# A change to a kernel

A Trainium2 kernel in raw Bass. Each change is traced through the code before it is run; then its result is given, and at the end why.

## The inputs

From the reference program:

~~~python
D_MODEL = 2048
BATCH = 1
SEQ = 256
DEPTH = 1
GRID_W = 64
CTX_LEN = 256
HEAD_DIM = 128
N_Q_HEADS = 16
N_KV_HEADS = 4
Q_PER_KV = N_Q_HEADS // N_KV_HEADS
ATTN_WIDTH = N_Q_HEADS * HEAD_DIM
KV_WIDTH = N_KV_HEADS * HEAD_DIM
N_FOURIER_GROUPS = 4
FOURIER_GROUP_DIM = 256
FOURIER_WIDTH = N_FOURIER_GROUPS * FOURIER_GROUP_DIM
N_BRANCHES = 2
Q_END = ATTN_WIDTH
K_END = Q_END + KV_WIDTH
V_END = K_END + KV_WIDTH
F_END = V_END + FOURIER_WIDTH
IN_WIDTH = F_END + N_BRANCHES * D_MODEL
D_FF = 4 * D_MODEL
N_MOD = 6
Q_BLOCK = 128
ROPE_THETA = 10000.0
ROPE_AXIS_PAIRS = HEAD_DIM // 4
EPS = 1e-6
kernel_name = 'hybrid_gqa_fnet_adaln_prefix_block'
_drawn_inputs = setup_inputs
def setup_inputs(seed: int = 0) -> dict:
    key = jax.random.key(seed)
    ks = jax.random.split(key, 17)
    def nrm(k, shape, scale):
        return jax.random.normal(k, shape, dtype=jnp.float32) * scale
    return {
        'x': nrm(ks[0], (BATCH, SEQ, D_MODEL), 1.0),
        'c': nrm(ks[1], (BATCH, D_MODEL), 1.0),
        'ctx': nrm(ks[2], (BATCH, CTX_LEN, D_MODEL), 1.0),
        'c_ctx': nrm(ks[3], (D_MODEL,), 1.0),
        'w_ada': nrm(ks[4], (DEPTH, D_MODEL, N_MOD * D_MODEL), 0.5 * D_MODEL ** -0.5),
        'b_ada': nrm(ks[5], (DEPTH, N_MOD * D_MODEL), 0.02),
        'norm1_g': 1.0 + nrm(ks[6], (DEPTH, D_MODEL), 0.02),
        'w_in': nrm(ks[7], (DEPTH, D_MODEL, IN_WIDTH), D_MODEL ** -0.5),
        'q_norm_g': 1.0 + nrm(ks[8], (DEPTH, HEAD_DIM), 0.02),
        'k_norm_g': 1.0 + nrm(ks[9], (DEPTH, HEAD_DIM), 0.02),
        'w_attn_o': nrm(ks[10], (DEPTH, ATTN_WIDTH, D_MODEL), ATTN_WIDTH ** -0.5),
        'w_fourier': nrm(ks[11], (DEPTH, FOURIER_WIDTH, D_MODEL), FOURIER_WIDTH ** -0.5),
        'w_out': nrm(ks[12], (DEPTH, D_MODEL, D_MODEL), D_MODEL ** -0.5),
        'norm2_g': 1.0 + nrm(ks[13], (DEPTH, D_MODEL), 0.02),
        'w1': nrm(ks[14], (DEPTH, D_MODEL, D_FF), D_MODEL ** -0.5),
        'w2': nrm(ks[15], (DEPTH, D_FF, D_MODEL), D_FF ** -0.5),
        'final_norm_g': 1.0 + nrm(ks[16], (D_MODEL,), 0.02),
    }
def setup_inputs(seed=0):
    import zlib
    import numpy as np
    out = dict(_drawn_inputs(seed))
    spreads = {}
    factors = {'ctx': 6.324,
     'norm1_g': 8.0,
     'q_norm_g': 8.0,
     'k_norm_g': 8.0,
     'norm2_g': 5.904,
     'final_norm_g': 2.914}
    for name, (base, spread) in spreads.items():
        noise = np.random.default_rng([zlib.crc32(name.encode()), seed]).standard_normal(out[name].shape)
        drawn = base * np.exp(spread * noise) if base else spread * noise
        out[name] = jnp.asarray(drawn.astype(out[name].dtype))
    for name, factor in factors.items():
        out[name] = (out[name] * factor).astype(out[name].dtype)
    return out
~~~

## The kernel

This version passes the check below. Parts that the changes do not touch are left out, as marked.

~~~python
from contextlib import ExitStack
import numpy as np
import concourse.bass as bass
from concourse import mybir
F32 = mybir.dt.float32
F32R = mybir.dt.float32r
ALU = mybir.AluOpType
ACT = mybir.ActivationFunctionType
AX = mybir.AxisListType
P = 128
D = 2048
T = 256
TB = T // P
KT = D // P
HD = 128
NH = 16
NKV = 4
QPK = NH // NKV
DFF = 4 * D
FW = 1024
FG = 256
NE = FG // 2 + 1
NO = FG // 2 - 1
NC = 1024
HC = 512
EPS = 1e-6
SCALE = HD ** -0.5
K0, V0, FO0, GA0, GF0 = 2048, 2560, 3072, 4096, 6144
RAW = 8
SPL = 4
AHEAD = 2
AHEAD_MODS = 2
GROUPS = 4
QUARTERS = 4
KV = [kind + str(q) for q in range(QUARTERS) for kind in "KV"]
CHUNKS = [(name, 2) for name in KV]
CHUNKS += [("F", 16), ("Q0", 16), ("Q1", 16), ("GA0", 16), ("GA1", 16),
          ("GF0", 16), ("GF1", 16), ("A0", 16), ("B0", 8), ("A1", 16), ("B1", 8), ("O0", 16), ("O1", 16)]
CI = {name: i for i, (name, _) in enumerate(CHUNKS)}
MODS = [kind + str(q) for q in range(QUARTERS) for kind in "SC"]
TWO_BLOCKS = KV + MODS
MOD_BANK = {"S": 4, "C": 7}
KV_BEHIND = [20, 24, 28, 34, 36, 40, 44, 50, 52, 56, 64, 64, 64, 64, 64, 64]
KV_TILES = [(name, n) for name in KV for n in range(2)]
# ... lines 45 to 51 left out
MODS_END = 1 + max(m for m, (name, _) in enumerate(TILES) if name in MODS)
for _name, _n in CHUNKS[len(KV):]:
    TILES += [(_name, k) for k in range(_n)]
LAST = {name: m for m, (name, _) in enumerate(TILES)}
FIRST = {name: TILES.index((name, 0)) for name in LAST}
M1 = len(TILES)
N1 = DFF // NC
M2 = M1 + N1 * KT
N2 = DFF // P * (D // NC)
CI1 = len(CHUNKS)
SPLITS = [m for m, (name, _) in enumerate(TILES) if name not in MODS]
NTH = {m: n for n, m in enumerate(SPLITS)}
SLOT_OF = {m: n % SPL for m, n in NTH.items()}
BEFORE = {m: SPLITS[n - SPL] if n >= SPL else None for m, n in NTH.items()}
W1 = len(SPLITS)
KV_AT = SPLITS[:len(KV_TILES)]
SPLIT_AHEAD = 2
SPLIT_AT = {16: [KV_AT[0]], 18: [KV_AT[1]]}
# ... lines 70 to 74 left out
GATE_ENDS = [LAST[name] for name in ("GA0", "GA1", "GF0", "GF1")]
# ... lines 76 to 82 left out
ADA_COLS = [6, 7, 8, 9, 4, 5, 10, 11]
SPLIT_POS = {m: p for p, tiles in SPLIT_AT.items() for m in tiles}
FETCH_AT = {KV_AT[0]: 14.5, KV_AT[1]: 16.5} | {m: SPLIT_POS[m] + 0.5 for m in KV_AT[2:]}
FETCH = sorted(range(M1), key=lambda m: FETCH_AT.get(m, m))
STREAM = []
ADA_AT = {}
ADA_END = {}
def pace(m):
    name, k = TILES[m]
    if m <= MODS_END:
        return 0.0
    if name == "F" or name == "B1" or (name == "GA0" and k < 10):
        return 0.6
    if (name == "Q1" and k < 6) or (name == "O0" and k < 8):
        return 0.8
    return 1.0
PER_UNIT = 128.0 / sum(pace(m) for m in range(M1 - 5))
# ... lines 100 to 112 left out
STREAM_AT = {("M", m): i for i, (kind, m, _) in enumerate(STREAM) if kind == "M"}
def quarter_end(q):
    return LAST[f"C{q}"]
MODULATE = {quarter_end(q) + 2: 2 * q for q in range(QUARTERS)}
MODULATE |= {19: 1} | {FIRST[f"K{q}"]: 2 * q + 1 for q in range(1, QUARTERS)}
KV_OUT = {FIRST[f"V{q}"]: f"K{q}" for q in range(QUARTERS)}
KV_OUT |= {FIRST[f"K{q + 1}" if q + 1 < QUARTERS else "F"]: f"V{q}" for q in range(QUARTERS)}
TAB_LOAD, TAB_K = FIRST["S2"] + 4, FIRST["C2"] + 2
MOD_COLS = {LAST[name] + (3 if name[0] == "S" else 2 if name in ("C1", "C2") else 1): p for p, name in enumerate(MODS)}
MOD_ADD = {LAST[name] + (5 if name[0] == "S" else 2): p for p, name in enumerate(MODS)}
XTR = {2 + n: [("x", n)] for n in range(4)} | {6 + n: [("c", n), ("x", 4 + n)] for n in range(4)}
# ... lines 124 to 126 left out
FOUR_LO = {FIRST["Q0"] + 10 + g: g for g in range(4)}
K_SQUARES = {LAST[f"K{QUARTERS - 1}"] + 1 + t: t for t in range(4)}
K_ROPE = {FIRST["F"] + (0, 2, 5, 8)[t]: t for t in range(4)}
KTR = {FIRST["F"] + 11 + t: t for t in range(4)}
SQ_Q = {FIRST["Q0"] + 16 + g: (0, g) for g in range(4)} | {FIRST["Q1"] + 17 + 2 * g: (1, g) for g in range(4)}
ROPE_Q = {FIRST["Q0"] + 17 + g: (0, g) for g in range(4)} | {FIRST["Q1"] + 19 + 2 * g: (1, g) for g in range(4)}
QTR = {FIRST["Q0"] + 19 + g: (0, g) for g in range(4)} | {FIRST["Q1"] + 21 + 2 * g: (1, g) for g in range(4)}
UNITS = NH * TB
SLOT0 = FIRST["Q1"] + 8
SLOTS = {SLOT0 + 2 * u: u for u in range(UNITS + 3)}
OH = {SLOT0 + 2 * UNITS + 1 + g: g for g in range(4)}
OL = {SLOT0 + 2 * (UNITS + 2) + g: g for g in range(4)}
MTR = {FIRST["B0"] + 10 + g: (0, g) for g in range(4)} | {FIRST["O0"] + 1 + g: (1, g) for g in range(4)}
ROWS_FIRST = (0, 2, 1, 3)
LAST_BANKS = (0, 2, 4, 6, 1, 3, 5, 7)
POOL_ADDS = (1, 3, 5)
SQUARES2 = (0, 1, 2, 3, 4, 6, 5, 7)
XS_NOW = 3
XS_PARTS = [[(0, NC), (NC, D)], [(0, HC), (HC, NC), (NC, D)]]
G1_LOAD, G2_LOAD = FIRST["Q0"] + 24, FIRST["A0"] + 4
X_LOAD = {FIRST["B1"] + 4 + 4 * i: i for i in range(4)}
ADA_SUM = {m + 1: (jc, 0) for m, jc in ADA_END.items() if jc < 6} | {m + 6: (jc, 1) for m, jc in ADA_END.items() if jc in (4, 5)}
GATE2 = [("ada", jc, half) for jc in (6, 7) for half in range(2)]
MISC = [("vec", 0)]
# ... lines 151 to 168 left out
MISC_AT, _uses = {}, {4: 0, 5: 0, 6: 0, 7: 0}
# ... lines 170 to 182 left out
HI = [("f", g) for g in range(4)] + [("o", g) for g in range(4)]
HI += [("m", k) for k in MTR.values()] + [("xs", f) for f in (0, 1, 3, 5, 7, 9, 11, 13, 15)]
HI_AT = {key: i + 1 for i, key in enumerate(HI)}
def block_program(nc, x, c, ctx_, c_ctx, w_ada, b_ada, norm1_g, w_in, q_norm_g, k_norm_g,
                  w_attn_o, w_fourier, w_out, norm2_g, w1, w2, final_norm_g,
                  identity, pairs, dft, rope_c, rope_s, out):
    with ExitStack() as stack:
# ... lines 190 to 197 left out
        def place(name, shape, dt, region, skip=0):
            return nc.alloc_sbuf_tensor_at(name, shape, dt, offset=where[region] + skip)
        def little(name, shape, dt=F32):
            t = nc.alloc_sbuf_tensor_at(name, shape, dt, offset=small[0])
            n = 4
            for d in shape[1:]:
                n *= d
            small[0] += (n + 31) // 32 * 32
            return t
        raw = place("raw", [P, RAW, NC], F32, "raw")
        wh = place("wh", [P, SPL, NC], F32R, "wh")
        wl = place("wl", [P, SPL, NC], F32R, "wl")
# ... lines 210 to 214 left out
        cT = [place(f"cT{i}", [P, KT, T], F32R, "c", i * 16384) for i in range(2)]
        oS = [place("oS0", [P, KT, T], F32R, "q"), place("oS1", [P, KT, T], F32R, "kv")]
        mT = [place(f"mT{i}", [P, KT, T], F32R, "h", i * 16384) for i in range(2)]
        h2T = [place(f"h2T{i}", [P, KT, T], F32R, "h", i * 16384) for i in range(2)]
        yT = [place(f"yT{i}", [P, FW // P, T], F32R, "f", i * 8192) for i in range(2)]
        hidS = [place(f"hidS{i}", [P, 2, 2, T], F32R, "f", 8192 + i * 4096) for i in range(2)]
        xt = place("xt", [P, TB, D], F32, "x")
        ct = place("ct", [P, TB, D], F32, "kv")
# ... lines 223 to 246 left out
        hs = place("hs", [P, TB, NC], F32, "f")
        hmod2 = place("hmod2", [P, 2, 2, T], F32, "f", 8192)
        hid = place("hid", [P, DFF // P, T], F32, "x")
        g1row = place("g1row", [P, D], F32, "g1")
        dft_sb = place("dft_sb", [P, TB, 3 * FG], F32, "g1")
        ropeC = place("ropeC", [P, TB, HD], F32, "g1", TB * 3 * FG * 4)
        ropeS = place("ropeS", [P, TB, HD], F32, "g1", TB * (3 * FG + HD) * 4)
# ... lines 254 to 290 left out
        bank = [stack.enter_context(nc.psum_tensor(f"bank{i}", [P, HC], F32)) for i in range(8)]
        def hi_slot(m):
            return wh[:, SLOT_OF[m], :]
        def lo_slot(m):
            return wl[:, SLOT_OF[m], :]
        def wait_x2(eng, i):
            n = sum(j <= i for j in POOL_ADDS)
            if i in POOL_ADDS:
                eng.wait_ge(x2_pool, n)
            else:
                eng.wait_ge(x2_ready, i + 1 - n)
        def last_part(t_all, b):
            n, half, t = b // 4, b // 2 % 2, b % 2
            return t_all[:, t, n * NC + half * HC:n * NC + (half + 1) * HC]
        def sem(name):
            return stack.enter_context(nc.semaphore(name))
# ... lines 307 to 311 left out
        raw_full = [sem(f"raw_full{i}") for i in range(RAW)]
# ... lines 313 to 332 left out
        wl_done = sem("wl_done")
        gemm_done = sem("gemm_done")
        bank_full = sem("bank_full")
        bank_free = sem("bank_free")
        misc_full = {b: sem(f"misc_full{b}") for b in (5, 6, 7)}
        misc_free = {b: sem(f"misc_free{b}") for b in (5, 6, 7)}
# ... lines 339 to 361 left out
        h2_lo = sem("h2_lo")
        hT_full = sem("hT_full")
        hid_ready = sem("hid_ready")
        hs_hi = sem("hs_hi")
        hs_lo = sem("hs_lo")
        z_full = sem("z_full")
        gz_ready = sem("gz_ready")
# ... lines 369 to 372 left out
        block = stack.enter_context(nc.Block())
        def misc_wait_full(eng, key):
            b, n = MISC_AT[key]
            eng.wait_ge(misc_full[b], n + 1)
            return bank[b]
        def misc_wait_freed(eng, key):
            b, n = MISC_AT[key]
            eng.wait_ge(misc_free[b], n + 1)
        def wait_bank(eng, ci, last, b):
            if b < 3:
                eng.wait_ge(bank_full, 3 * ci + b + 1)
            else:
                eng.wait_ge(gemm_done, last + 1)
        @block.sync
        def _(sp):
            def slot_free(s):
                if s < RAW:
                    return
                kind, a, k = STREAM[s - RAW]
                if kind == "M" and TILES[a][0] in MODS:
                    sp.wait_ge(gemm_done, a + 1)
                elif kind == "M":
                    sp.wait_ge(wl_done, NTH[a] + 1)
                else:
                    sp.wait_ge(mac_step, a * KT + k + 1)
            def tile_source(m):
                name, k = TILES[m]
# ... lines 400 to 413 left out
            for n in range(4):
                t, source = ((xt, x), (ct, ctx_))[n // 2]
                sp.dma_start(t[:, n % 2, :], source[n % 2 * P:(n % 2 + 1) * P, :]).then_inc(tokens_in[n], 16)
            for s, (kind, a, k) in enumerate(STREAM):
                if kind == "M" and a == G1_LOAD:
                    b, n = MISC_AT["four2", 3]
                    sp.wait_ge(misc_full[b], n + 1)
                    sp.dma_start(g1row[:], b_ada[2 * D:3 * D].partition_broadcast(P)).then_inc(g1_in, 16)
                if kind == "M" and a == G2_LOAD:
                    sp.wait_ge(pv_done, UNITS)
                    sp.dma_start(g2row[:], b_ada[5 * D:6 * D].partition_broadcast(P)).then_inc(g2_in, 16)
                if kind == "M" and a in X_LOAD:
                    n, t = divmod(X_LOAD[a], TB)
                    sp.wait_ge(gemm_done, LAST["A1"] + 1)
                    sp.dma_start(x1[:, t, n * NC:(n + 1) * NC], x[t * P:(t + 1) * P, n * NC:(n + 1) * NC]).then_inc(xr_in, 16)
                slot_free(s)
                if kind == "M":
# ... lines 431 to 434 left out
                if kind == "M" and TILES[a][0] in TWO_BLOCKS:
                    dst = dst.rearrange("p (t n) -> p t n", t=2)
                sp.dma_start(dst, src).then_inc(raw_full[s % RAW], 16)
            def load_w1(i, k):
                s = S1 + k
                if isinstance(i, int) and i == 0 and k < RAW:
                    slot_free(s)
                else:
                    sp.wait_ge(wl_done, i * KT + (W1 + k - RAW + 1))
                sp.dma_start(raw[:, s % RAW, :], w1[k * P:(k + 1) * P, bass.ts(i, NC)])\
                    .then_inc(raw_full[s % RAW], 16)
            for k in range(KT):
                load_w1(0, k)
            with nc.sync.Fori(1, N1) as i:
                for k in range(KT):
                    load_w1(i, k)
            with nc.sync.Fori(0, N2 // 8) as g:
                for j in range(8):
                    sp.wait_ge(wl_done, g * 8 + (W2 + j - RAW + 1))
                    sp.dma_start(raw[:, (S1 + j) % RAW, :],
                                 w2[bass.ds(g * 512 + (j // 2) * P, P), (j % 2) * NC:(j % 2 + 1) * NC])\
                        .then_inc(raw_full[(S1 + j) % RAW], 16)
            sp.wait_ge(x1_ready, 8)
            sp.dma_start(fgrow[:], final_norm_g.partition_broadcast(P)).then_inc(fg_in, 16)
            for b in range(TB):
                for half in range(2):
                    part = slice(half * NC, (half + 1) * NC)
                    sp.wait_ge(res_ready, 2 * b + half + 1)
                    sp.dma_start(out[b * P:(b + 1) * P, part], res[:, b, part]).then_inc(stored, 16)
            sp.wait_ge(stored, 16 * 2 * TB)
        @block.gpsimd
        def _(pool):
# ... lines 467 to 471 left out
            def then(ins):
                steps[0] += 1
                ins.then_inc(pool_step, 1)
                pool.wait_ge(pool_step, steps[0])
            def rstd(result, total, mean, width, n):
                then(nc.gpsimd.tensor_scalar(mean, total, 1.0 / width, EPS, ALU.mult, ALU.add))
                return nc.gpsimd.tensor_tensor(result, mean, half_neg[:, 0:n], ALU.pow)
# ... lines 479 to 486 left out
            for ch in range(2):
# ... lines 488 to 490 left out
                then(nc.gpsimd.tensor_scalar(qs[:, ch, :], rsq[:, ch, :], SCALE, None, ALU.mult))
                nc.gpsimd.tensor_scalar(nqs[:, ch, :], qs[:, ch, :], -1.0, None, ALU.mult).then_inc(rstd_ready, 1)
            for parts, result, seen, early, n in ((ss1, rs1, sq1_ready, (5, 7), 4), (ss2, rs2, sq2_ready, (3, 7), 6)):
                for t in range(TB):
# ... lines 495 to 511 left out
        def _(act):
# ... lines 513 to 520 left out
            def token_squares(n):
                t = (xt, ct)[n // 2]
                act.wait_ge(tokens_in[n], 16)
                if n:
                    act.wait_ge(sqx_ready, n)
                nc.scalar.activation(junk_x[:], t[:, n % 2, :], ACT.Square, accum_out=ssx[:, n:n + 1])\
                    .then_inc(sqx_ready, 1)
# ... lines 528 to 536 left out
            def split_hi(slot_wait, s, slot, n_raw):
                act.wait_ge(raw_full[s % RAW], n_raw)
                if slot_wait is not None:
                    act.wait_ge(gemm_done, slot_wait)
                nc.scalar.activation(slot, raw[:, s % RAW, :], ACT.Copy).then_inc(wh_done, 1)
            def modulate_hi(k):
                for vv, dst in enumerate((hT, cT)):
                    n = 2 * k + vv
                    act.wait_ge(h_tmp, 2 * n + 2)
                    nc.scalar.activation(dst[0][:, 2 * k:2 * k + 2, :], hmod[:, vv, :, :], ACT.Copy).then_inc(h_hi, 1)
            def evacuate(name, func, dest, banks=range(4), **kw):
                for b in banks:
                    wait_bank(act, CI[name], LAST[name], b)
                    nc.scalar.activation(dest(b), bank[b][:], func, **kw).then_inc(bank_free, 1)
            def cut(t, col):
                return lambda b: t[:, b % 2, col + b // 2 * HC:col + (b // 2 + 1) * HC]
            def squares(src, junk, total, seen, n):
                for h in range(4):
                    if n + h:
                        act.wait_ge(seen, n + h)
                    nc.scalar.activation(junk(h), src(h), ACT.Square, accum_out=total(h)).then_inc(seen, 1)
            def gate_out(m, banks):
                name, ch = TILES[m][0], int(TILES[m][0][2])
                if name == "GA0":
                    misc_wait_full(act, ("q", (1, 3)))
                evacuate(name, ACT.Tanh, cut(gateA if name[1] == "A" else gateF, ch * NC), banks, scale=0.5)
            def post(m):
# ... lines 564 to 675 left out
                for ch in range(2):
                    if m == LAST[f"O{ch}"]:
                        for i, b in enumerate(ROWS_FIRST if ch else range(4)):
# ... lines 679 to 685 left out
                            for key in {1: GATE2[:1], 2: GATE2[1:2], 3: GATE2[2:]}.get(i, []) if ch else []:
                                _, jc, half = key
                                bank_g = misc_wait_full(act, key)
                                nc.scalar.activation(acc[:, jc % 2, half * HC:(half + 1) * HC], bank_g[:], ACT.Copy)\
                                    .then_inc(misc_free[MISC_AT[key][0]], 1)
            def modulate2_hi(g):
                def high(j0, j1):
                    nc.scalar.activation(h2T[0][:, 2 * g + j0:2 * g + j1, :], hmod2[:, g % 2, j0:j1, :], ACT.Copy)\
                        .then_inc(hi_done, 1)
                if g == 0:
                    act.wait_ge(h2_tmp, 1)
                    high(0, 1)
                misc_wait_freed(act, ("xs", g))
                high(1 if g == 0 else 0, 2)
            for m in range(M1):
# ... lines 701 to 709 left out
                if m in MODULATE:
                    modulate_hi(MODULATE[m])
            def hi_1(i, k):
                s = S1 + k
                split_hi(i * KT + (M1 + k - SPL + 1), s, wh[:, k % SPL, :], i * (16 * KT // RAW) + 16 * (s // RAW + 1))
            def hidden(i, g):
                act.wait_ge(hT_full, i * 4 + (g + 1))
                nc.scalar.activation(hid[:, bass.ds(i * 8 + 2 * g, 2), :], bank[4 + g][:].rearrange("p (f t) -> p f t", f=2),
                                     ACT.Square).then_inc(hid_ready, 1)
            for k in range(KT):
                hi_1(0, k)
                if k < AHEAD:
                    post(M1 - AHEAD + k)
                if k == AHEAD - 1:
                    for g in range(XS_NOW):
                        modulate2_hi(g)
                if XS_NOW <= k < 8:
                    modulate2_hi(k)
            with nc.scalar.Fori(1, N1) as i:
                for k in range(KT):
                    hi_1(i, k)
                    if 3 <= k < 7:
                        hidden(i - 1, k - 3)
            def hi_2(g, j):
                s = S1 + j
                if j % 4 == 0:
                    q = j // 4
                    if not (isinstance(g, int) and g == 0):
                        act.wait_ge(gemm_done, g * 8 + (M2 + j - 4))
                    nc.scalar.activation(hidS[0][:, q, :, :], hid[:, bass.ds(g * 4 + 2 * q, 2), :], ACT.Copy)\
                        .then_inc(hs_hi, 1)
                split_hi(g * 8 + (M2 + j - SPL + 1), s, wh[:, j % SPL, :],
                         g * (16 * 8 // RAW) + 16 * ((s + (M2 - M1)) // RAW + 1))
            for j in range(8):
                hi_2(0, j)
                if j == 1:
                    for g in range(4):
                        hidden(N1 - 1, g)
            with nc.scalar.Fori(1, N2 // 8) as g:
                for j in range(8):
                    hi_2(g, j)
# ... lines 751 to 759 left out
        def _(dve):
            steps = [0]
            def then(ins):
                steps[0] += 1
                ins.then_inc(dve_step, 1)
                dve.wait_ge(dve_step, steps[0])
# ... lines 766 to 780 left out
            def rope_tables(which):
                pair = gq[:, which, :].rearrange("p (j two) -> p j two", two=2)
                for t in range(TB):
                    then(nc.vector.tensor_tensor(tabC[:, t, :], ropeC[:, t, :], gq[:, which, :], ALU.mult))
                    s_in = ropeS[:, t, :].rearrange("p (j two) -> p j two", two=2)
                    s_out = tabS[:, t, :].rearrange("p (j two) -> p j two", two=2)
                    for e in range(2):
                        then(nc.vector.tensor_tensor(s_out[:, :, e], s_in[:, :, e], pair[:, :, 1 - e], ALU.mult))
# ... lines 789 to 823 left out
            def split_lo(n_wh, s, hi, lo):
                dve.wait_ge(wh_done, n_wh)
                nc.vector.tensor_tensor(lo, raw[:, s % RAW, :], hi.bitcast(F32), ALU.subtract)\
                    .then_inc(wl_done, 1)
# ... lines 828 to 843 left out
            def rotate(src, dst, t, n):
                c_b = tabC[:, t, :].unsqueeze(1).to_broadcast([P, n, HD])
                s_b = tabS[:, t, :].rearrange("p (j two) -> p j two", two=2)
                s4 = src.rearrange("p (h j two) -> p h j two", h=n, two=2)
                d4 = dst.rearrange("p (h j two) -> p h j two", h=n, two=2)
                for e in range(2):
                    then(nc.vector.tensor_tensor(d4[:, :, :, e], s4[:, :, :, 1 - e],
                                                 s_b[:, :, e].unsqueeze(1).to_broadcast([P, n, HD // 2]), ALU.mult))
                s3 = src.rearrange("p (h d) -> p h d", h=n)
                then(nc.vector.tensor_tensor(s3, s3, c_b, ALU.mult))
                return nc.vector.tensor_tensor(dst, dst, src, ALU.add)
            def cut(t, col):
                return lambda b: t[:, b % 2, col + b // 2 * HC:col + (b // 2 + 1) * HC]
            def post(m):
# ... lines 858 to 947 left out
                for ch in range(2):
# ... lines 949 to 965 left out
                    if m == LAST[f"O{ch}"]:
                        dve.wait_ge(xr_in, 16 * 4)
                        for i, b in enumerate(ROWS_FIRST if ch else range(4)):
# ... lines 969 to 975 left out
                            part = cut(x1, ch * NC)(b)
                            nc.vector.tensor_tensor(part, part, scr[:, i, :], ALU.add).then_inc(x1_ready, 1)
                if m in MTR:
                    ch, g = MTR[m]
# ... lines 980 to 982 left out
                    nc.vector.scalar_tensor_tensor(mT[1][:, f:f + 2, :].rearrange("p f t -> p (f t)"), b[:], 0.5,
                                                   mT[0][:, f:f + 2, :].rearrange("p f t -> p (f t)").bitcast(F32),
                                                   ALU.mult, ALU.subtract)\
                        .then_inc(misc_free[MISC_AT["m", (ch, g)][0]], 1)
            def modulate2(g):
                b = misc_wait_full(dve, ("xs", g))
                if g >= 2:
                    dve.wait_ge(h2_lo, g)
                for j, done in ((0, h2_tmp), (1, misc_free[MISC_AT["xs", g][0]])):
                    f = 2 * g + j
                    nc.vector.tensor_scalar(hmod2[:, g % 2, j, :], b[:, j * T:(j + 1) * T], gain2[:, f:f + 1],
                                            mods2[:, 0, f:f + 1], ALU.mult, ALU.add).then_inc(done, 1)
            def modulate2_lo(g):
                def low(j0, j1):
                    dve.wait_ge(hi_done, HI_AT["xs", 2 * g + j1 - 1])
                    nc.vector.tensor_tensor(h2T[1][:, 2 * g + j0:2 * g + j1, :], hmod2[:, g % 2, j0:j1, :],
                                            h2T[0][:, 2 * g + j0:2 * g + j1, :].bitcast(F32), ALU.subtract).then_inc(h2_lo, 1)
                dve.wait_ge(h2_tmp, g + 1)
                if g == 0:
                    low(0, 1)
                misc_wait_freed(dve, ("xs", g))
                low(1 if g == 0 else 0, 2)
            def add_up(name):
                for b in range(4):
                    part = {"K": kraw, "V": v}[name[0]][:, b, :]
                    wait_bank(dve, CI[name], LAST[name], b)
                    dve.wait_ge(bank_free, 4 * (CI[name] - 2) + b + 1)
                    nc.vector.tensor_tensor(part, part, bank[b][:], ALU.add).then_inc(bank_free, 1)
            for m in range(M1):
                if m in KV_OUT and KV_OUT[m] not in ("K0", "V0"):
# ... lines 1013 to 1021 left out
                for before in POSTS.get(m, []):
                    post(before)
            def lo_1(i, k):
                split_lo(i * KT + (W1 + k + 1), S1 + k, wh[:, k % SPL, :], wl[:, k % SPL, :])
            def relu(i):
                for b in range(4):
                    if b < 3:
                        dve.wait_ge(bank_full, i * 3 + (3 * CI1 + b + 1))
                    else:
                        dve.wait_ge(gemm_done, i * KT + (M1 + KT))
                    if b == 0:
                        if not (isinstance(i, int) and i == 0):
                            dve.wait_ge(hT_full, i * 4)
                    nc.vector.tensor_scalar(hs[:, b % 2, b // 2 * HC:(b // 2 + 1) * HC], bank[b][:], 0.0, None, ALU.max)\
                        .then_inc(bank_free, 1)
            for k in range(KT):
                lo_1(0, k)
                if k < AHEAD:
                    post(M1 - AHEAD + k)
# ... lines 1041 to 1061 left out
                        misc_wait_freed(dve, key)
                    part = g2row[:, half * NC:(half + 1) * NC]
                    then(nc.vector.tensor_tensor(part, part, acc[:, half, :], ALU.add))
            with nc.vector.Fori(1, N1) as i:
                for k in range(KT):
                    lo_1(i, k)
                    if k == 1:
                        relu(i - 1)
            def lo_2(g, j):
                if j % 4 == 0:
                    q = j // 4
                    dve.wait_ge(hs_hi, g * 2 + (q + 1))
                    nc.vector.tensor_tensor(hidS[1][:, q, :, :], hid[:, bass.ds(g * 4 + 2 * q, 2), :],
                                            hidS[0][:, q, :, :].bitcast(F32), ALU.subtract).then_inc(hs_lo, 1)
                split_lo(g * 8 + (W2 + j + 1), S1 + j, wh[:, j % SPL, :], wl[:, j % SPL, :])
            for j in range(8):
                lo_2(0, j)
                if j == 1:
                    relu(N1 - 1)
            with nc.vector.Fori(1, N2 // 8) as g:
                for j in range(8):
                    lo_2(g, j)
            for i, b in enumerate(LAST_BANKS):
# ... lines 1085 to 1090 left out
                then(ins)
                nc.vector.tensor_tensor(last_part(x1, b), last_part(x1, b), scr2[:, b, :], ALU.add).then_inc(x2_ready, 1)
            dve.wait_ge(fg_in, 16)
            wait_x2(dve, 7)
# ... lines 1095 to 1102 left out
        def _(pe):
            def misc_take(key):
                b, n = MISC_AT[key]
                if n:
                    pe.wait_ge(misc_free[b], n)
                return bank[b], misc_full[b]
            def products(b, terms, start, stop):
                for j, (a_hi, a_lo, w_hi, w_lo) in enumerate(terms):
                    first, last = start and j == 0, stop and j == len(terms) - 1
                    nc.tensor.matmul(bank[b][:], a_hi, w_hi, start=first, stop=False)
                    nc.tensor.matmul(bank[b][:], a_hi, w_lo, start=False, stop=False)
                    ins = nc.tensor.matmul(bank[b][:], a_lo, w_hi, start=False, stop=last)
                return ins
            def tile_products(a, k, slot, banks, start, stop, free=None):
                for n, b in enumerate(banks):
                    half, t = n // 2, n % 2
                    if free is not None:
                        pe.wait_ge(bank_free, free + n)
                    w = slice(half * HC, (half + 1) * HC)
                    cols_t = slice(t * P, (t + 1) * P)
                    ins = products(b, [(a[0][:, k, cols_t], a[1][:, k, cols_t], wh[:, slot, w], wl[:, slot, w])], start, stop)
                    if n == 3:
                        ins.then_inc(gemm_done, 1)
                    elif stop:
                        ins.then_inc(bank_full, 1)
            pe.wait_ge(ident_in, 32)
            pe.wait_ge(vec_in, 96)
# ... lines 1130 to 1133 left out
            def token_transposes(key, src, f0):
                b, full = misc_take(key)
                for n in range(4):
                    f, t = f0 + n // 2, n % 2
                    ins = nc.tensor.transpose(b[:, n * P:(n + 1) * P], src[:, t, f * P:(f + 1) * P], ident[:])
                ins.then_inc(full, 1)
# ... lines 1140 to 1244 left out
            for m, (name, k) in enumerate(TILES):
# ... lines 1246 to 1251 left out
                if name in MODS:
# ... lines 1253 to 1257 left out
                    for j in range(2):
                        kk = 2 * k + j
                        rows_k = slice(kk % GROUPS * P // GROUPS, (kk % GROUPS + 1) * P // GROUPS)
                        ins = nc.tensor.matmul(bank[MOD_BANK[name[0]]][rows_k, :], cc32[:, kk, :],
                                               raw[:, s % RAW, j * HC:(j + 1) * HC],
                                               start=(kk < GROUPS), stop=(kk >= KT - GROUPS))
                    ins.then_inc(gemm_done, 1)
                elif name in KV:
                    for t in range(4):
                        if k == 0 and CI[name]:
                            pe.wait_ge(bank_free, 4 * CI[name] - 3 + t)
                        a = hT if t < TB else cT
                        cols_t = slice(t % 2 * P, (t % 2 + 1) * P)
# ... lines 1271 to 1273 left out
                        if t == 3:
                            ins.then_inc(gemm_done, 1)
                        elif last:
                            ins.then_inc(bank_full, 1)
                else:
                    a = {"A": oS, "B": yT, "O": mT}.get(name[0], hT)
# ... lines 1280 to 1284 left out
                    if name[0] == "O" and k % 2 == 0 and name == "O0":
                        misc_wait_freed(pe, ("m", divmod(k // 2, 4)))
                    if m == M1 - 2:
                        continue
                    if m == M1 - 1:
                        for i, b in enumerate(ROWS_FIRST):
# ... lines 1291 to 1293 left out
                            if i < 3:
                                ins.then_inc(bank_full, 1)
                        ins.then_inc(gemm_done, 2)
                    else:
                        tile_products(a, k, m % SPL, range(4), k == 0, last, 4 * CI[name] - 3 if k == 0 else None)
                hook(m)
            def xs_transposes(g):
                pe.wait_ge(xs_ready, 3 if g < 2 else 4 if g < 4 else 5)
                token_transposes(("xs", g), xs, 2 * g)
# ... lines 1303 to 1308 left out
            for g in range(XS_NOW):
                xs_transposes(g)
            pe.wait_ge(bank_free, 4 * CI1)
            def first_product(i, k):
                pe.wait_ge(wl_done, i * KT + (W1 + k + 1))
                if isinstance(i, int) and i == 0 and (k == 1 or k % 2 == 0):
                    pe.wait_ge(h2_lo, k + 1 if k < 2 else 2 + k // 2)
                tile_products(h2T, k, k % SPL, range(4), k == 0, k == KT - 1,
                              i * 4 + (4 * CI1 - 3) if k == 0 else None)
            def hidden_transposes(i, g):
                if g == 0:
                    pe.wait_ge(bank_free, i * 4 + 4 * (CI1 + 1))
                if isinstance(i, int) and i == 0:
                    if g in (1, 2, 3):
                        pe.wait_ge(misc_free[4 + g], _uses[4 + g])
                else:
                    pe.wait_ge(hid_ready, i * 4 + (g - 3))
                for n in range(4):
                    f, t = 2 * g + n // 2, n % 2
                    ins = nc.tensor.transpose(bank[4 + g][:, n * P:(n + 1) * P], hs[:, t, f * P:(f + 1) * P], ident[:])
                ins.then_inc(hT_full, 1)
            for k in range(KT):
                first_product(0, k)
                if XS_NOW + k < 8:
                    xs_transposes(XS_NOW + k)
            for k in range(KT):
                first_product(1, k)
                if 1 <= k < 5:
                    hidden_transposes(0, k - 1)
            with nc.tensor.Fori(2, N1) as i:
                for k in range(KT):
                    first_product(i, k)
                    if 1 <= k < 5:
                        hidden_transposes(i - 1, k - 1)
            for g in range(4):
                hidden_transposes(N1 - 1, g)
            def second_product(g, j, start):
                if j % 4 == 0:
                    pe.wait_ge(hs_lo, g * 2 + (j // 4 + 1))
                pe.wait_ge(wl_done, g * 8 + (W2 + j + 1))
                n = j % 2
                if start and j == 0:
                    pe.wait_ge(bank_free, 4 * (CI1 + N1))
                if start and j == 1:
                    pe.wait_ge(hid_ready, 4 * N1)
                q, e = divmod(j // 2, 2)
                tile_products([hidS[0][:, q, :, :], hidS[1][:, q, :, :]], e, j % SPL, range(4 * n, 4 * n + 4),
                              start and j < 2, False)
# ... lines 1357 to 1364 left out
            def last_products(b, blocks, stop):
                n, w, cols_t = b // 4, slice(b // 2 % 2 * HC, (b // 2 % 2 + 1) * HC), slice(b % 2 * P, (b % 2 + 1) * P)
                return products(b, [(hidS[0][:, 1, e, cols_t], hidS[1][:, 1, e, cols_t], wh[:, 2 * e + n, w],
                                     wl[:, 2 * e + n, w]) for e in blocks], False, stop)
            early = LAST_BANKS[:4]
            for b in early:
                pe.wait_ge(wl_done, W2 + N2 - 3 + b // 4)
                last_products(b, [0], False)
            for b in LAST_BANKS:
                if b in early:
                    pe.wait_ge(wl_done, W2 + N2 - 1 + b // 4)
                last_products(b, [1] if b in early else [0, 1], True).then_inc(z_full, 1)
def constants():
# ... lines 1378 to 1387 left out
    return {
        "identity": np.eye(P, dtype=np.float32),
        "pairs": np.tile(np.eye(P // GROUPS, 2, dtype=np.float32), (GROUPS, 1)),
# ... lines 1391 to 1394 left out
INPUTS = ["x", "c", "ctx", "c_ctx", "w_ada", "b_ada", "norm1_g", "w_in", "q_norm_g", "k_norm_g", "w_attn_o",
          "w_fourier", "w_out", "norm2_g", "w1", "w2", "final_norm_g"]
def kernel(**inputs):
# ... lines 1398 to 1407 left out
    for name, a in arrays.items():
        args.append(nc.dram_tensor(name, a.shape, mybir.dt.from_np(a.dtype), kind="ExternalInput").ap())
    out = nc.dram_tensor("out_0", (T, D), F32, kind="ExternalOutput").ap()
# ... lines 1411 to 1414 left out
~~~

## The check

Each version is built for the chip and then run in the instruction-level simulator with its race detector on. The run must end, and the outputs must be finite and agree with the reference within bounds. A version can fail by a data race, a semaphore race, a deadlock, NaN or inf, wrong values, a read of memory that it has not written, or a refusal by the build. The simulator fills memory that was never written with NaN and refuses most reads of bytes that still belong to an earlier tile.

## Change 1, to the kernel above

~~~diff
--- before.py
+++ after.py
@@ -215,7 +215,8 @@
         cT = [place(f"cT{i}", [P, KT, T], F32R, "c", i * 16384) for i in range(2)]
         oS = [place("oS0", [P, KT, T], F32R, "q"), place("oS1", [P, KT, T], F32R, "kv")]
         mT = [place(f"mT{i}", [P, KT, T], F32R, "h", i * 16384) for i in range(2)]
-        h2T = [place(f"h2T{i}", [P, KT, T], F32R, "h", i * 16384) for i in range(2)]
+        h2S = place("h2S", [P, 2, KT, T], F32R, "h")
+        h2T = [h2S[:, i, :, :] for i in range(2)]
         yT = [place(f"yT{i}", [P, FW // P, T], F32R, "f", i * 8192) for i in range(2)]
         hidS = [place(f"hidS{i}", [P, 2, 2, T], F32R, "f", 8192 + i * 4096) for i in range(2)]
         xt = place("xt", [P, TB, D], F32, "x")
@@ -247,6 +248,7 @@
         hs = place("hs", [P, TB, NC], F32, "f")
         hmod2 = place("hmod2", [P, 2, 2, T], F32, "f", 8192)
         hid = place("hid", [P, DFF // P, T], F32, "x")
+        fsum = place("fsum", [P, 2, 4, T], F32, "f")
         g1row = place("g1row", [P, D], F32, "g1")
         dft_sb = place("dft_sb", [P, TB, 3 * FG], F32, "g1")
         ropeC = place("ropeC", [P, TB, HD], F32, "g1", TB * 3 * FG * 4)
@@ -362,6 +364,8 @@
         h2_lo = sem("h2_lo")
         hT_full = sem("hT_full")
         hid_ready = sem("hid_ready")
+        fsum_done = sem("fsum_done")
+        fsum_ready = sem("fsum_ready")
         hs_hi = sem("hs_hi")
         hs_lo = sem("hs_lo")
         z_full = sem("z_full")
@@ -441,8 +445,13 @@
                     slot_free(s)
                 else:
                     sp.wait_ge(wl_done, i * KT + (W1 + k - RAW + 1))
-                sp.dma_start(raw[:, s % RAW, :], w1[k * P:(k + 1) * P, bass.ts(i, NC)])\
-                    .then_inc(raw_full[s % RAW], 16)
+                if isinstance(i, int) and i == 0:
+                    dst, src = raw[:, s % RAW, :], w1[k * P:(k + 1) * P, 0:NC]
+                else:
+                    half, kk = divmod(k, KT // 2)
+                    dst = raw[:, s % RAW, :].rearrange("p (t n) -> p t n", t=2)
+                    src = w1[kk * 2 * P:(kk + 1) * 2 * P, bass.ds(i * NC + half * HC, HC)].rearrange("(t p) n -> p t n", p=P)
+                sp.dma_start(dst, src).then_inc(raw_full[s % RAW], 16)
             for k in range(KT):
                 load_w1(0, k)
             with nc.sync.Fori(1, N1) as i:
@@ -712,10 +721,14 @@
             def hi_1(i, k):
                 s = S1 + k
                 split_hi(i * KT + (M1 + k - SPL + 1), s, wh[:, k % SPL, :], i * (16 * KT // RAW) + 16 * (s // RAW + 1))
-            def hidden(i, g):
-                act.wait_ge(hT_full, i * 4 + (g + 1))
-                nc.scalar.activation(hid[:, bass.ds(i * 8 + 2 * g, 2), :], bank[4 + g][:].rearrange("p (f t) -> p f t", f=2),
+            def hidden(g):
+                act.wait_ge(hT_full, g + 1)
+                nc.scalar.activation(hid[:, 2 * g:2 * g + 2, :], bank[4 + g][:].rearrange("p (f t) -> p f t", f=2),
                                      ACT.Square).then_inc(hid_ready, 1)
+            def square_sum(i, half):
+                act.wait_ge(fsum_ready, i * 2 + (half - 1))
+                nc.scalar.activation(hid[:, bass.ds(i * 8 + 4 * half, 4), :], fsum[:, half, :, :], ACT.Square)\
+                    .then_inc(hid_ready, 1)
             for k in range(KT):
                 hi_1(0, k)
                 if k < AHEAD:
@@ -725,11 +738,19 @@
                         modulate2_hi(g)
                 if XS_NOW <= k < 8:
                     modulate2_hi(k)
-            with nc.scalar.Fori(1, N1) as i:
+            for k in range(KT):
+                hi_1(1, k)
+                if 3 <= k < 7:
+                    hidden(k - 3)
+                if k == 11:
+                    square_sum(1, 0)
+            with nc.scalar.Fori(2, N1) as i:
                 for k in range(KT):
                     hi_1(i, k)
-                    if 3 <= k < 7:
-                        hidden(i - 1, k - 3)
+                    if k == 3:
+                        square_sum(i - 1, 1)
+                    if k == 11:
+                        square_sum(i, 0)
             def hi_2(g, j):
                 s = S1 + j
                 if j % 4 == 0:
@@ -742,9 +763,8 @@
                          g * (16 * 8 // RAW) + 16 * ((s + (M2 - M1)) // RAW + 1))
             for j in range(8):
                 hi_2(0, j)
-                if j == 1:
-                    for g in range(4):
-                        hidden(N1 - 1, g)
+                if j == 3:
+                    square_sum(N1 - 1, 1)
             with nc.scalar.Fori(1, N2 // 8) as g:
                 for j in range(8):
                     hi_2(g, j)
@@ -1023,17 +1043,26 @@
                     post(before)
             def lo_1(i, k):
                 split_lo(i * KT + (W1 + k + 1), S1 + k, wh[:, k % SPL, :], wl[:, k % SPL, :])
-            def relu(i):
+            def relu():
                 for b in range(4):
-                    if b < 3:
-                        dve.wait_ge(bank_full, i * 3 + (3 * CI1 + b + 1))
-                    else:
-                        dve.wait_ge(gemm_done, i * KT + (M1 + KT))
-                    if b == 0:
-                        if not (isinstance(i, int) and i == 0):
-                            dve.wait_ge(hT_full, i * 4)
+                    wait_bank(dve, CI1, M1 + KT - 1, b)
                     nc.vector.tensor_scalar(hs[:, b % 2, b // 2 * HC:(b // 2 + 1) * HC], bank[b][:], 0.0, None, ALU.max)\
                         .then_inc(bank_free, 1)
+            def add_halves(i, half):
+                if isinstance(i, int) and i == 1:
+                    dve.wait_ge(hT_full, 4)
+                else:
+                    dve.wait_ge(hid_ready, i * 2 + (half + 1))
+                for f in range(4):
+                    if f < 3:
+                        dve.wait_ge(bank_full, i * 6 + (3 * CI1 - 3 + 3 * half + f + 1))
+                    else:
+                        dve.wait_ge(gemm_done, i * KT + (M1 + 8 * half + 8))
+                    b = bank[4 * half + f]
+                    nc.vector.tensor_reduce(fsum[:, half, f, :], b[:].rearrange("p (v t) -> p t v", v=2), AX.X, ALU.add)\
+                        .then_inc(fsum_done, 1)
+                dve.wait_ge(fsum_done, i * 8 + (4 * half - 4))
+                nc.vector.tensor_scalar(fsum[:, half, :, :], fsum[:, half, :, :], 0.0, None, ALU.max).then_inc(fsum_ready, 1)
             for k in range(KT):
                 lo_1(0, k)
                 if k < AHEAD:
@@ -1062,11 +1091,19 @@
                         misc_wait_freed(dve, key)
                     part = g2row[:, half * NC:(half + 1) * NC]
                     then(nc.vector.tensor_tensor(part, part, acc[:, half, :], ALU.add))
-            with nc.vector.Fori(1, N1) as i:
+            for k in range(KT):
+                lo_1(1, k)
+                if k == 1:
+                    relu()
+                if k == 9:
+                    add_halves(1, 0)
+            with nc.vector.Fori(2, N1) as i:
                 for k in range(KT):
                     lo_1(i, k)
                     if k == 1:
-                        relu(i - 1)
+                        add_halves(i - 1, 1)
+                    if k == 9:
+                        add_halves(i, 0)
             def lo_2(g, j):
                 if j % 4 == 0:
                     q = j // 4
@@ -1077,7 +1114,7 @@
             for j in range(8):
                 lo_2(0, j)
                 if j == 1:
-                    relu(N1 - 1)
+                    add_halves(N1 - 1, 1)
             with nc.vector.Fori(1, N2 // 8) as g:
                 for j in range(8):
                     lo_2(g, j)
@@ -1309,48 +1346,62 @@
             for g in range(XS_NOW):
                 xs_transposes(g)
             pe.wait_ge(bank_free, 4 * CI1)
-            def first_product(i, k):
-                pe.wait_ge(wl_done, i * KT + (W1 + k + 1))
-                if isinstance(i, int) and i == 0 and (k == 1 or k % 2 == 0):
+            def first_product(k):
+                pe.wait_ge(wl_done, W1 + k + 1)
+                if k == 1 or k % 2 == 0:
                     pe.wait_ge(h2_lo, k + 1 if k < 2 else 2 + k // 2)
-                tile_products(h2T, k, k % SPL, range(4), k == 0, k == KT - 1,
-                              i * 4 + (4 * CI1 - 3) if k == 0 else None)
-            def hidden_transposes(i, g):
+                tile_products(h2T, k, k % SPL, range(4), k == 0, k == KT - 1, 4 * CI1 - 3 if k == 0 else None)
+            def hidden_transposes(g):
                 if g == 0:
-                    pe.wait_ge(bank_free, i * 4 + 4 * (CI1 + 1))
-                if isinstance(i, int) and i == 0:
-                    if g in (1, 2, 3):
-                        pe.wait_ge(misc_free[4 + g], _uses[4 + g])
+                    pe.wait_ge(bank_free, 4 * (CI1 + 1))
                 else:
-                    pe.wait_ge(hid_ready, i * 4 + (g - 3))
+                    pe.wait_ge(misc_free[4 + g], _uses[4 + g])
                 for n in range(4):
                     f, t = 2 * g + n // 2, n % 2
                     ins = nc.tensor.transpose(bank[4 + g][:, n * P:(n + 1) * P], hs[:, t, f * P:(f + 1) * P], ident[:])
                 ins.then_inc(hT_full, 1)
+            def feature_product(i, k):
+                half, kk = divmod(k, KT // 2)
+                slot = k % SPL
+                pe.wait_ge(wl_done, i * KT + (W1 + k + 1))
+                for f in range(4):
+                    out = bank[4 * half + f]
+                    if kk == 0:
+                        if not (isinstance(i, int) and i == 1):
+                            pe.wait_ge(fsum_done, i * 8 + (4 * half + f - 15))
+                        elif half:
+                            pe.wait_ge(hid_ready, f + 1)
+                        else:
+                            pe.wait_ge(bank_free, 4 * CI1 + f + 1)
+                    for j in range(2):
+                        cols_f = slice(j * HC + f * P, j * HC + (f + 1) * P)
+                        block = 2 * kk + j
+                        nc.tensor.matmul(out[:].rearrange("p (v t) -> p v t", v=2), wh[:, slot, cols_f], h2S[:, :, block, :],
+                                         start=(block == 0), stop=False)
+                        ins = nc.tensor.matmul(out[:, 0:T], wl[:, slot, cols_f], h2T[0][:, block, :],
+                                               start=False, stop=(block == KT - 1))
+                    if f == 3:
+                        ins.then_inc(gemm_done, 1)
+                    elif kk == KT // 2 - 1:
+                        ins.then_inc(bank_full, 1)
             for k in range(KT):
-                first_product(0, k)
+                first_product(k)
                 if XS_NOW + k < 8:
                     xs_transposes(XS_NOW + k)
             for k in range(KT):
-                first_product(1, k)
+                feature_product(1, k)
                 if 1 <= k < 5:
-                    hidden_transposes(0, k - 1)
+                    hidden_transposes(k - 1)
             with nc.tensor.Fori(2, N1) as i:
                 for k in range(KT):
-                    first_product(i, k)
-                    if 1 <= k < 5:
-                        hidden_transposes(i - 1, k - 1)
-            for g in range(4):
-                hidden_transposes(N1 - 1, g)
+                    feature_product(i, k)
             def second_product(g, j, start):
                 if j % 4 == 0:
                     pe.wait_ge(hs_lo, g * 2 + (j // 4 + 1))
                 pe.wait_ge(wl_done, g * 8 + (W2 + j + 1))
                 n = j % 2
-                if start and j == 0:
-                    pe.wait_ge(bank_free, 4 * (CI1 + N1))
-                if start and j == 1:
-                    pe.wait_ge(hid_ready, 4 * N1)
+                if start and j < 2:
+                    pe.wait_ge(fsum_done, 8 * (N1 - 2) + 4 * (j + 1))
                 q, e = divmod(j // 2, 2)
                 tile_products([hidS[0][:, q, :, :], hidS[1][:, q, :, :]], e, j % SPL, range(4 * n, 4 * n + 4),
                               start and j < 2, False)
~~~

### Trace

1. The hunks in order.
- `h2S [P,2,KT,T]` replaces two tensors at "h"; `h2T[i]` become views of it.
- `fsum [P,2,4,T]` F32 at "f"+0.
- Semaphores `fsum_done`, `fsum_ready`.
- `load_w1`: for i≥1, two 128-row blocks × 512 columns per `raw` slot.
- ACT: `hidden(g)` only for chunk 0; `square_sum` reads `fsum`, writes `hid`; trip i=1 peeled; tail call at j==3.
- DVE: `relu()` only for chunk 0; `add_halves` reduces banks 0-7 into `fsum`; tail call at j==1.
- PE: `feature_product` into `bank[4*half+f]`; transposes only for chunk 0; new wait in `second_product`.

N1 = 8192/1024 = 8, KT = 16, SPL = 4, RAW = 8.

2. Layout and values. `h2S[:,1]` starts 16·256·4 = 16384 bytes in, the old offset. `fsum` takes 2·4·256·4 = 8192 bytes, exactly those of `hs`, and ends where `hidS` and `hmod2` begin. Tile k holds rows (2kk+j)·128 at columns j·512.., features i·1024+half·512+f·128. `block = 2*kk + j` matches those rows. The first matmul writes wh·h_hi to columns 0:256 and wh·h_lo to 256:512; the second adds wl·h_hi to 0:256. `start` is set only at block 0 and covers the whole bank, so one group is open per bank. The reduce over v sums the halves. `hid` block i·8+4·half+f matches the features. The arithmetic holds.

3. Legality. The moving operand has 512 columns, and the output is one bank of 512 fp32, the limit in the Trainium skill's "PSUM — Partial Sum Buffer". Both operands are F32R from SBUF. The reduce has one PSUM input and an fp32 SBUF output. The DMA's partition is dim 0 on the SBUF side. No printed operand breaks a stated rule.

4. Counts. `gemm_done`: one per tile, unchanged. `bank_full`: 3·CI1+3 after chunk 0, then 3 per half. add_halves(1,0) waits 3·CI1+4..6 and `gemm_done` M1+24 (16 + 8 tiles); add_halves(7,1) waits 3·CI1+43..45 and M1+128. These match. `fsum_done` totals 8(i−1)+4(half+1) = 8i+4half−4, as waited. `fsum_ready` is 2i+half−1, as `square_sum` waits. `hid_ready`: 4 from `hidden`, then square_sum(i,half) brings 2i+half+3.

5. Can `fsum` overwrite bytes still being read? add_halves(1,0) waits `hT_full ≥ 4`, the last transpose reading `hs`. add_halves(1,1) runs inside the loop with i a register and waits `hid_ready ≥ 4`; it follows the first wait on DVE anyway. add_halves(2,0) waits 5 = square_sum(1,0); add_halves(7,1) waits 16 = square_sum(6,1). The first, and each from i=2 on, names the previous reader of that half. The max after the reduces sits behind `fsum_done`.

6. Bank reuse. i=1, half 0 waits `bank_free ≥ 4*CI1+f+1` (relu of bank f); half 1 waits `hid_ready ≥ f+1` (`hidden(f)` read bank 4+f). i=2, half 0, f=0 waits `fsum_done ≥ 1`; i=7, half 1, f=3 waits 48 = reduce (6,1,3). `second_product` waits 52 and 56, the reduces of (7,0) and (7,1). All banks are guarded.

7. Cycles in the main loop? add_halves at k==9 needs PE tile k=7, which needs only `lo_1(i,7)`, earlier on DVE. `square_sum(i,0)` at k==11 follows DVE's k==9, which needs `hi_1(i,9)`. In the tail, `lo_2(0,1)` needs `hi_2(0,1)`, waiting `gemm_done ≥ M2−2`; add_halves(7,1) needs M2 and `hid_ready ≥ 16`, reached at i=7, k=3. `hi_2(0,4)` needs `gemm_done ≥ M2+1`, second_product j=0, whose `fsum_done ≥ 52` came at i=7, k=9. Nothing waits on itself.

8. `hid` is written and read on ACT. Does the copy `hidS[0] ← hid[g*4+2q : +2]` in `hi_2` always follow completion of its writer? The `hid` write carries `hid_ready`; ACT never waits on it. The Trainium skill's "VectorE: DVE Perf Modes" warns that a same-engine read-after-write is treated as needing a semaphore, so queue order is not taken as closing this. A chain would close it: another engine waits on `hid_ready`, and ACT waits on that engine.

The old code had `pe.wait_ge(hid_ready, 4 * N1)` at j==1. It covered every `hid` write, and ACT's later `gemm_done` waits inherited it. The change removed that line. The remaining waits on `hid_ready` are PE's 1..4 at i=1 and DVE's in add_halves, whose largest value is 16.

- Blocks 0-7 (`hidden`): values 1..4, seen by PE at i=1; ACT's `gemm_done` waits in `hi_1` carry them. Closed.
- Chunks 1-6: square_sum(6,1) is value 16, seen by DVE in add_halves(7,1), which raises `fsum_ready` to 14; ACT waits for that in square_sum(7,1). Closed for blocks 8-55.
- square_sum(7,0) is value 17 and writes blocks 56-59. square_sum(7,1) is value 18 and writes blocks 60-63. No printed line waits for 17 or 18.

N2 = 64·2 = 128, so g runs to 15. `hi_2(14,0)` reads blocks 56-57, `hi_2(14,4)` 58-59, g=15 reads 60-63. Its waits are `gemm_done` and `raw_full`. PE's knowledge comes through `hs_lo` and `wl_done` from DVE, and DVE's through `hs_hi` and `wh_done` from ACT.

9. Can that indirect path close step 8? DVE waits on `wh_done` from `hi_2(0,4)`, an ACT instruction issued after square_sum(7,1). If completion of a later ACT instruction implies completion of earlier ones, the chain `wh_done` → `wl_done` → `gemm_done` → `hi_2(14,0)` orders both writes. The Trainium skill's "PSUM — Partial Sum Buffer" calls the ScalarE queue strict FIFO, but states completion in program order only for matmuls; for ScalarE completion the Trainium skill does not say. The code shows a related case, and it needs checking: the old `hi_2(0,0)` and `hi_2(0,4)` read blocks 0-3, whose `hid_ready` values PE had waited for at i=2. So every old `hid` read had an explicit wait on the writer's own semaphore. DVE's `split_lo` signals `wl_done` while `hidS[1]` has its own `hs_lo`, so there too the code waits per writer. The increments are attached to engine instructions, and a FIFO engine with one write port retires `hi_2(0,4)` after the Square issued before it; in real time more than a hundred ACT instructions and PE round trips lie between write and read. The order is therefore very probable but rests on FIFO retirement, not on a direct wait.

10. Remaining places. `hidS[0]` written by `hi_2(0,0)` aliases `hmod2`, not `fsum`; no new overlap. `scr2` and `res` are placed in lines left out. Lines 1357-1364 of the second product are left out as well. `load_w1(0,k)` keeps its old source; the loop's `bass.ds(i * NC + half * HC, HC)` ends at 8192 for i=7, half 1, in bounds.

11. Weighing. Counts, banks, values and deadlock checks close in steps 2-7. The riskiest new access is `hi_2`'s read of `hid` blocks 56-63, after `pe.wait_ge(hid_ready, 4 * N1)` was dropped. It is closed only by `dve.wait_ge(wh_done, n_wh)` on a later ACT instruction, passed on through `wl_done` and `gemm_done` to `act.wait_ge(gemm_done, g * 8 + (M2 + j - 4))`. With a strict FIFO queue that chain should count as ordering. The forecast is a pass; a data race on `hid` is the most likely failure otherwise.

Verdict before the run: it passes the check (chance of passing: 66 in 100).

### Result

The version passed the check. It also gave the right result on a Trainium2 chip.

## Why change 1 passed

A near version read memory that it had not written, or went out of bounds:

~~~text
RuntimeError: Attempt to read data for sbuf tensor h2S_66 (id: 23) accessed memory that's potentially conflicting with
  - h2T0_64 (line 199, 
~~~

From that version to this one:

~~~diff
--- before.py
+++ after.py
@@ -216,6 +216,6 @@
         oS = [place("oS0", [P, KT, T], F32R, "q"), place("oS1", [P, KT, T], F32R, "kv")]
         mT = [place(f"mT{i}", [P, KT, T], F32R, "h", i * 16384) for i in range(2)]
-        h2T = [place(f"h2T{i}", [P, KT, T], F32R, "h", i * 16384) for i in range(2)]
         h2S = place("h2S", [P, 2, KT, T], F32R, "h")
+        h2T = [h2S[:, i, :, :] for i in range(2)]
         yT = [place(f"yT{i}", [P, FW // P, T], F32R, "f", i * 8192) for i in range(2)]
         hidS = [place(f"hidS{i}", [P, 2, 2, T], F32R, "f", 8192 + i * 4096) for i in range(2)]
~~~

The weak place is the new moving operand `h2S[:, :, block, :]` in `feature_product`, which reads high and low halves in one matmul. Its bytes come from `modulate2_hi`, writing `h2T[0]`, and `modulate2_lo`, writing `h2T[1]`. The line `h2T = [h2S[:, i, :, :] for i in range(2)]` makes both views of `h2S`, so writer and reader use one tensor. The second view starts 16·256·4 = 16384 bytes in, the old offset.

The near version kept `place(f"h2T{i}", [P, KT, T], F32R, "h", i * 16384)` and placed `h2S` over the same bytes. Nothing wrote under the name `h2S`. The message names the pair: a read of `h2S_66` conflicting with `h2T0_64`. The instruction is not named; it is likely the first matmul of `feature_product(1, 0)`, the only printed reader of `h2S`.

The rule comes from the check and the message: most reads of bytes that still belong to another tensor are refused, here the read of `h2S`. The near version addresses identical bytes, so it would likely compute correctly on the chip (not run).

`mT` also lies over "h" in the passing version; the `h2T` writes take those bytes for `h2S` before `pe.wait_ge(h2_lo, ...)` lets `first_product` read them.

The trace in hindsight. Steps 1 and 2 held the deciding fact, the views at 16384, but never asked who writes under `h2S`; step 11 ranked the `hid` read riskiest instead. Steps 4 to 6 recount correctly.

Step 7 is too narrow in "needs only `lo_1(i,7)`": that is tile k=7's own wait, but PE must first issue the half's tile at kk == 0, which also waits on `fsum_done`, or at i=1 on `bank_free`; DVE raises both earlier, so no cycle follows.

Step 9 guessed at in-order ScalarE retirement. The race detector accepted the read of `hid` blocks 56-63, and the chip run was right. Step 8 is incomplete in "`hid` is written and read on ACT": `lo_2` on DVE reads the same blocks, behind `dve.wait_ge(hs_hi, ...)`. Step 11's "closed only by" `wh_done` is too narrow, because `hs_hi` and `hs_lo` carry the same order from `hi_2(0,4)` to PE. Step 10 rested on left-out lines only for where `scr2` and `res` lie and for the rest of the second product.

To carry over. When a change adds a wider tensor over bytes that other names already hold, so that one matmul can read both halves, check that the writers write through views of the new tensor and not through the old names.
